# Deeper prefetch of the first adaLN modulation weights, using the split-weight buffers before their first use

A Trainium2 kernel in raw Bass, reviewed for correctness before it was run.

## The reference

~~~python
import math
import jax, jax.numpy as jnp
from jax import lax
import numpy as np
D_MODEL = 2048
BATCH = 1
SEQ = 256
DEPTH = 2
CHUNK = 64
Q_BLOCK = 128
EPS = 1e-6
DA_HEADS = 6
DA_QK = 64
DA_V = 128
MLA_HEADS = 6
MLA_Q_RANK = 512
MLA_KV_RANK = 256
MLA_NOPE = 128
MLA_ROPE = 64
MLA_V = 128
ROPE_THETA = 10000.0
SG_GROUPS = 4
SG_CH = 128
SG_LEN = 128
D_FF = 5632
CONV_W = 3
DA_WIDTH = DA_HEADS * DA_V
MLA_WIDTH = MLA_HEADS * MLA_V
SG_WIDTH = SG_GROUPS * SG_CH
D_MIX = DA_WIDTH + MLA_WIDTH + SG_WIDTH
SPLITS = (DA_HEADS * 2 * DA_QK, DA_HEADS * 2 * DA_QK, DA_WIDTH,
          MLA_Q_RANK, MLA_KV_RANK, MLA_ROPE, SG_WIDTH, SG_WIDTH)
IN_COLS = sum(SPLITS)
SPLIT_IDX = tuple(int(i) for i in np.cumsum(SPLITS)[:-1])
ALIBI_SLOPES = tuple(2.0 ** (-8.0 * (h + 1) / DA_HEADS) for h in range(DA_HEADS))
kernel_name = 'hymba_style_diffattn_mla_sgu_convffn_adaln'
def rms_norm(x, gain=None):
    xf = x.astype(jnp.float32)
    y = xf * lax.rsqrt(jnp.mean(xf * xf, axis=-1, keepdims=True) + EPS)
    if gain is not None:
        y = y * gain.astype(jnp.float32)
    return y.astype(x.dtype)
def rope_cos_sin(pos):
    half = MLA_ROPE // 2
    inv = ROPE_THETA ** (-jnp.arange(half, dtype=jnp.float32) / half)
    ang = pos.astype(jnp.float32)[..., None] * inv
    return jnp.cos(ang)[:, :, None, :], jnp.sin(ang)[:, :, None, :]
def apply_rope(x, cos, sin):
    xf = x.astype(jnp.float32)
    x1, x2 = jnp.split(xf, 2, axis=-1)
    return jnp.concatenate([x1 * cos - x2 * sin, x2 * cos + x1 * sin], axis=-1).astype(x.dtype)
def to_heads(t):
    return t.transpose(0, 2, 1, 3)
def chunk_causal_attention(qs, ks, v, coefs, alibi=None):
    B, H, S, _ = v.shape
    nb = S // Q_BLOCK
    scale = qs[0].shape[-1] ** -0.5
    key_chunk = jnp.arange(S) // CHUNK
    blocks = lambda t: t.reshape(B, H, nb, Q_BLOCK, t.shape[-1]).transpose(2, 0, 1, 3, 4)
    q_blocks = tuple(blocks(q) for q in qs)
    if alibi is not None:
        slopes, pos = alibi
        posf = pos.astype(jnp.float32)
        pos_blocks = posf.reshape(B, nb, Q_BLOCK).transpose(1, 0, 2)
    else:
        pos_blocks = jnp.zeros((nb, B, Q_BLOCK), jnp.float32)
    def step(args):
        qb, pb, ib = args
        q_chunk = (ib * Q_BLOCK + jnp.arange(Q_BLOCK)) // CHUNK
        mask = key_chunk[None, :] <= q_chunk[:, None]
        bias = 0.0
        if alibi is not None:
            dist = jnp.abs(pb[:, :, None] - posf[:, None, :])
            bias = -slopes[None, :, None, None] * dist[:, None]
        probs = 0.0
        for q_i, k_i, c_i in zip(qb, ks, coefs):
            s = jnp.einsum('bhqd,bhkd->bhqk', q_i, k_i).astype(jnp.float32) * scale + bias
            s = jnp.where(mask, s, -jnp.inf)
            probs = probs + c_i * jax.nn.softmax(s, axis=-1)
        return jnp.einsum('bhqk,bhkd->bhqd', probs.astype(v.dtype), v)
    out = lax.map(step, (q_blocks, pos_blocks, jnp.arange(nb)))
    return out.transpose(1, 2, 0, 3, 4).reshape(B, H, S, v.shape[-1])
def diff_attention(q, k, v, pos, slopes, q_gain, k_gain, lq1, lk1, lq2, lk2, head_gain, lam_init):
    B, S, _ = q.shape
    q = rms_norm(q.reshape(B, S, DA_HEADS, 2, DA_QK), q_gain)
    k = rms_norm(k.reshape(B, S, DA_HEADS, 2, DA_QK), k_gain)
    v = v.reshape(B, S, DA_HEADS, DA_V)
    lam = (jnp.exp(jnp.sum(lq1 * lk1)) - jnp.exp(jnp.sum(lq2 * lk2)) + lam_init).astype(jnp.float32)
    o = chunk_causal_attention(
        (to_heads(q[..., 0, :]), to_heads(q[..., 1, :])),
        (to_heads(k[..., 0, :]), to_heads(k[..., 1, :])),
        to_heads(v), (1.0, -lam), alibi=(slopes, pos))
    o = rms_norm(o, head_gain[:, None, :]) * (1.0 - lam_init)
    return o.transpose(0, 2, 1, 3).reshape(B, S, DA_WIDTH)
def latent_attention(q_a, kv_a, k_rope, cos, sin, q_a_gain, w_uq, kv_a_gain, w_ukv, q_gain, k_gain):
    B, S, _ = q_a.shape
    q = (rms_norm(q_a, q_a_gain) @ w_uq).reshape(B, S, MLA_HEADS, MLA_NOPE + MLA_ROPE)
    kv = (rms_norm(kv_a, kv_a_gain) @ w_ukv).reshape(B, S, MLA_HEADS, MLA_NOPE + MLA_V)
    k_nope, v = kv[..., :MLA_NOPE], kv[..., MLA_NOPE:]
    k_r = jnp.broadcast_to(k_rope[:, :, None, :], (B, S, MLA_HEADS, MLA_ROPE))
    k = jnp.concatenate([k_nope, k_r], axis=-1)
    q = rms_norm(q, q_gain)
    k = rms_norm(k, k_gain)
    q = jnp.concatenate([q[..., :MLA_NOPE], apply_rope(q[..., MLA_NOPE:], cos, sin)], axis=-1)
    k = jnp.concatenate([k[..., :MLA_NOPE], apply_rope(k[..., MLA_NOPE:], cos, sin)], axis=-1)
    o = chunk_causal_attention((to_heads(q),), (to_heads(k),), to_heads(v), (1.0,))
    return o.transpose(0, 2, 1, 3).reshape(B, S, MLA_WIDTH)
def spatial_gating(u, v, v_gain, w_s, b_s):
    B, S, _ = u.shape
    u = jax.nn.gelu(u).reshape(B, S, SG_GROUPS, SG_CH)
    v = rms_norm(jax.nn.gelu(v).reshape(B, S, SG_GROUPS, SG_CH), v_gain)
    v = v.reshape(B, S // SG_LEN, SG_LEN, SG_GROUPS, SG_CH)
    w = w_s * jnp.tril(jnp.ones((SG_LEN, SG_LEN), w_s.dtype))
    s = jnp.einsum('gts,bnsgc->bntgc', w, v) + b_s.T[None, None, :, :, None]
    return (u * s.reshape(B, S, SG_GROUPS, SG_CH)).reshape(B, S, SG_WIDTH)
def conv_ffn(h, w_up, conv_w, conv_b, w_down):
    a = h @ w_up
    S = a.shape[1]
    ap = jnp.pad(a, ((0, 0), (CONV_W - 1, 0), (0, 0)))
    y = conv_b + a * conv_w[CONV_W - 1]
    for j in range(CONV_W - 1):
        y = y + ap[:, j:j + S] * conv_w[j]
    g, val = jnp.split(y, 2, axis=-1)
    return (jax.nn.silu(g) * val) @ w_down
def setup_inputs(seed: int = 0) -> dict:
    key = jax.random.key(seed)
    keys = jax.random.split(key, 32)
    counter = [0]
    def nxt():
        k = keys[counter[0]]
        counter[0] += 1
        return k
    def nrm(shape, scale):
        return jax.random.normal(nxt(), shape, jnp.float32) * scale
    def gain(shape):
        return 1.0 + nrm(shape, 0.02)
    L, D = DEPTH, D_MODEL
    x = nrm((BATCH, SEQ, D), 1.0)
    c = nrm((BATCH, D), 1.0)
    offset = jax.random.randint(nxt(), (BATCH, 1), 0, 1024, jnp.int32)
    positions = offset + jnp.arange(SEQ, dtype=jnp.int32)[None, :]
    return {
        'x': x,
        'c': c,
        'positions': positions,
        'w_ada': nrm((L, D, 6 * D), 0.01),
        'b_ada': nrm((L, 6 * D), 0.01),
        'w_in': nrm((L, D, IN_COLS), D ** -0.5),
        'da_q_gain': gain((L, DA_QK)),
        'da_k_gain': gain((L, DA_QK)),
        'da_lq1': nrm((L, DA_QK), 0.1),
        'da_lk1': nrm((L, DA_QK), 0.1),
        'da_lq2': nrm((L, DA_QK), 0.1),
        'da_lk2': nrm((L, DA_QK), 0.1),
        'da_head_gain': gain((L, DA_HEADS, DA_V)),
        'mla_q_a_gain': gain((L, MLA_Q_RANK)),
        'mla_w_uq': nrm((L, MLA_Q_RANK, MLA_HEADS * (MLA_NOPE + MLA_ROPE)), MLA_Q_RANK ** -0.5),
        'mla_kv_a_gain': gain((L, MLA_KV_RANK)),
        'mla_w_ukv': nrm((L, MLA_KV_RANK, MLA_HEADS * (MLA_NOPE + MLA_V)), MLA_KV_RANK ** -0.5),
        'mla_q_gain': gain((L, MLA_NOPE + MLA_ROPE)),
        'mla_k_gain': gain((L, MLA_NOPE + MLA_ROPE)),
        'sg_v_gain': gain((L, SG_GROUPS, SG_CH)),
        'sg_w': nrm((L, SG_GROUPS, SG_LEN, SG_LEN), SG_LEN ** -0.5),
        'sg_b': gain((L, SG_GROUPS, SG_LEN)),
        'w_out': nrm((L, D_MIX, D), D_MIX ** -0.5),
        'ffn_w_up': nrm((L, D, 2 * D_FF), D ** -0.5),
        'ffn_conv_w': nrm((L, CONV_W, 2 * D_FF), CONV_W ** -0.5),
        'ffn_conv_b': nrm((L, 2 * D_FF), 0.01),
        'ffn_w_down': nrm((L, D_FF, D), D_FF ** -0.5),
    }
def reference(x, c, positions, w_ada, b_ada, w_in, da_q_gain, da_k_gain, da_lq1, da_lk1,
              da_lq2, da_lk2, da_head_gain, mla_q_a_gain, mla_w_uq, mla_kv_a_gain, mla_w_ukv,
              mla_q_gain, mla_k_gain, sg_v_gain, sg_w, sg_b, w_out, ffn_w_up, ffn_conv_w,
              ffn_conv_b, ffn_w_down):
    cond = jax.nn.silu(c)
    slopes = jnp.asarray(ALIBI_SLOPES, jnp.float32)
    cos, sin = rope_cos_sin(positions)
    for l in range(DEPTH):
        mod = (cond @ w_ada[l] + b_ada[l])[:, None, :]
        sh1, sc1, g1, sh2, sc2, g2 = jnp.split(mod, 6, axis=-1)
        h = rms_norm(x) * (1.0 + sc1) + sh1
        z = h @ w_in[l]
        da_q, da_k, da_v, q_a, kv_a, k_rope, sg_u, sg_v = jnp.split(z, SPLIT_IDX, axis=-1)
        lam_init = 0.8 - 0.6 * math.exp(-0.3 * l)
        out_a = diff_attention(da_q, da_k, da_v, positions, slopes, da_q_gain[l], da_k_gain[l],
                               da_lq1[l], da_lk1[l], da_lq2[l], da_lk2[l], da_head_gain[l], lam_init)
        out_b = latent_attention(q_a, kv_a, k_rope, cos, sin, mla_q_a_gain[l], mla_w_uq[l],
                                 mla_kv_a_gain[l], mla_w_ukv[l], mla_q_gain[l], mla_k_gain[l])
        out_c = spatial_gating(sg_u, sg_v, sg_v_gain[l], sg_w[l], sg_b[l])
        mix = jnp.concatenate([out_a, out_b, out_c], axis=-1) @ w_out[l]
        x = x + g1 * mix
        h = rms_norm(x) * (1.0 + sc2) + sh2
        x = x + g2 * conv_ffn(h, ffn_w_up[l], ffn_conv_w[l], ffn_conv_b[l], ffn_w_down[l])
    return x
_drawn_inputs = setup_inputs
def setup_inputs(seed=0):
    import zlib
    import numpy as np
    out = dict(_drawn_inputs(seed))
    spreads = {}
    factors = {'b_ada': 3.642,
     'da_q_gain': 8.0,
     'da_k_gain': 8.0,
     'da_lq1': 8.0,
     'da_lk1': 6.446,
     'da_lq2': 6.615,
     'da_lk2': 8.0,
     'da_head_gain': 8.0,
     'mla_q_a_gain': 8.0,
     'mla_kv_a_gain': 8.0,
     'mla_q_gain': 8.0,
     'mla_k_gain': 8.0,
     'sg_v_gain': 8.0,
     'sg_b': 8.0,
     'ffn_conv_b': 8.0}
    for name, (base, spread) in spreads.items():
        noise = np.random.default_rng([zlib.crc32(name.encode()), seed]).standard_normal(out[name].shape)
        drawn = base * np.exp(spread * noise) if base else spread * noise
        out[name] = __import__('jax').numpy.asarray(drawn.astype(out[name].dtype))
    for name, factor in factors.items():
        out[name] = (out[name] * factor).astype(out[name].dtype)
    return out
~~~

## The kernel before

This version passed the check below.

Parts that the change does not touch are left out, as marked.

~~~python
from collections import deque, namedtuple
from contextlib import ExitStack
import numpy as np
import concourse.bass as bass
from concourse import mybir
ALU = mybir.AluOpType
ACT = mybir.ActivationFunctionType
AX_X = mybir.AxisListType.X
F32 = mybir.dt.float32
F32R = mybir.dt.float32r
I32 = mybir.dt.int32
P = 128
D = 2048
S = 256
L = 2
KC = D // P
NH = 6
DA_QK = 64
SGG = 4
D_FF = 5632
EPS = 1e-6
ROPE_COL = 3072
LAM_INIT = [0.8 - 0.6 * float(np.exp(-0.3 * l)) for l in range(L)]
SLOPES = [2.0 ** (-8.0 * (h + 1) / NH) for h in range(NH)]
DA_SCALE = DA_QK ** -0.5
MLA_SCALE = 192 ** -0.5
KEYS = 384
C_ID, C_ONE, C_BLK, C_ROT, C_TRIL, C_MASK = (P * i for i in range(6))
C_SEL = C_MASK + KEYS
C_INV = C_SEL + 1
C_EPS = C_INV + 1
C_ROW2 = C_EPS + 1
C_ROW1 = C_ROW2 + 2 * (2 * NH - 2) + 2
C_N = C_ROW1 + 2 * (NH - 1) + 1
G_LAYER = 22
def gcol(l, what, i=0):
    at = {"qg": 0, "kg": 1, "hg": 2, "qa": 8, "kva": 12, "mqn": 14, "mqr": 15, "mkn": 16, "mkr": 17, "sgv": 18}
    return KC + G_LAYER * l + at[what] + i
COL_BADA = KC + G_LAYER * L
COL_CONV = COL_BADA + 96 * L
FFC = 2 * D_FF // P
N_COLS = COL_CONV + 4 * FFC * L
PASS_BLOCKS = (8, 8, 6)
N_BLOCKS = sum(PASS_BLOCKS)
LAST_DOWN = (len(PASS_BLOCKS) - 1, 7)
UNIT = 1024
SUM_LAG, TURN_LAG = 3, 2
UP_SHARE, DOWN_SHARE = 0.75, 1.35
RAWS, SPLITS, ADAS = 4, 4, 5
N_FIRST = 2 + L
N_SMALL = L * (8 + 6 + 4 + 1 + 1 + 4) + 2
J_N1, J_QA, J_KVA, J_DAQ, J_DAK, J_MK, J_MQ, J_O, J_N2 = range(9)
SUBS = {J_N1: 16, J_QA: 2, J_KVA: 1, J_DAQ: 3, J_DAK: 3, J_MK: 3, J_MQ: 6, J_O: 3, J_N2: 16}
R_DA, R_MQ, R_SG, R_N = 0, 24, 36, 44
DAQ_PAIRS, DAK_PAIRS, DAV_PAIRS = (0, 1, 2), (3, 4, 5), (6, 7, 8)
QA_PAIRS, KVA_PAIR, SGU_PAIRS, SGV_PAIRS = (9, 10), 11, (12, 13), (14, 15)
TOKEN_PAIRS = DAV_PAIRS + SGV_PAIRS
TWO_PAIRS = DAQ_PAIRS + DAK_PAIRS
EARLY_PAIRS = DAQ_PAIRS + DAK_PAIRS + DAV_PAIRS + (KVA_PAIR,)
SPREAD_FROM = (QA_PAIRS[1], QA_PAIRS[1])
LATE_PAIRS = QA_PAIRS + SGV_PAIRS + SGU_PAIRS + ("kr",)
BATCHES = [(0, (0, 1, 2, 3, 8, 9, 10, 11)), (0, (4, 5, 6, 7, 12, 13, 14, 15))]
BATCHES += [(l, tuple(range(8 * v, 8 * v + 8))) for l in range(L) for v in range(6) if (l, v) >= (0, 2)]
N_BATCH = len(BATCHES)
VECTOR_HALVES = (5, 7, 9, 10, 11, 12, 13, 14, 15, 16, 17, 19, 21, 22, 23)
def mixed_batch(b):
    return 2 * b not in VECTOR_HALVES and 2 * b + 1 in VECTOR_HALVES
def ring_order(b):
    if mixed_batch(b):
        return [8 * b + 4 * (1 - x % 2) + x // 2 for x in range(8)]
    return list(range(8 * b, 8 * b + 8))
RING = [g for b in range(N_BATCH) for g in ring_order(b)]
PLACE = {g: x for x, g in enumerate(RING)}
def part_at(m):
    return 4 * RING[m // 4] + m % 4
def load_of(part):
    return 4 * PLACE[part // 4] + part % 4
Unit = namedtuple("Unit", "what l i b k0 kt first last ph")
def win_phase(l, pair):
    return 1 if l == 0 and pair in EARLY_PAIRS else 0
def added(l, j):
    return j == J_N2 or (j == J_N1 and l > 0)
class Plan:
    def __init__(self):
        self.steps, self.units = [], []
        self.queue, self.second = deque(), deque()
        self.ada_g, self.ada_debt, self.ada_rate, self.turns = 0, 0.0, 0.0, []
        self.hold, self.ada_part, self.sums, self.weight = False, 0, [], 1
        self.pace, self.pace_debt = 1.0, 0.0
        self.build()
        self.place_splits()
        self.tables()
    def add(self, *t):
        self.steps.append(t)
    def burst(self):
        g = RING[self.ada_g]
        self.add("ab", g)
        for q in range(4):
            m = 4 * self.ada_g + q + ADAS
            if m < 4 * 8 * N_BATCH:
                self.add("ald", m)
        if g % 8 == (3 if mixed_batch(g // 8) else 7):
            self.add("acopy", g // 8)
            self.turns.append([1, g // 8])
        self.ada_g += 1
    def vector_part(self):
        m = 4 * self.ada_g + self.ada_part
        self.add("av", m)
        if m + ADAS < 32 * N_BATCH:
            self.add("ald", m + ADAS)
        self.ada_part += 1
        if self.ada_part == 4:
            g = RING[self.ada_g]
            self.ada_part, self.ada_g = 0, self.ada_g + 1
            if g % 4 == 3:
                self.sums.append([SUM_LAG, g // 8, g % 8 // 4])
    def tick(self, by=1):
        for due in (self.turns, self.sums):
# ... lines 119 to 124 left out
        while self.sums and self.sums[0][0] <= 0:
            _, b, d = self.sums.pop(0)
            assert not self.turns
            self.add("asum", b, d)
            if d == 1 and not mixed_batch(b):
                self.add("acopy", b)
                self.turns.append([TURN_LAG, b])
    def vector_next(self):
        return self.ada_g < 8 * N_BATCH and RING[self.ada_g] // 4 in VECTOR_HALVES
    def half_begins(self):
        return self.ada_part == 0 and RING[self.ada_g] % 4 == 0
    def ada(self, share):
        had = len(self.turns)
        self.tick()
        self.ada_debt += self.ada_rate * share * (self.weight if self.vector_next() else 1)
        if self.hold or self.ada_g >= min(self.ada_end, 8 * N_BATCH):
            return
        if self.vector_next():
            if self.ada_debt >= 0.25 and not (self.sums and self.half_begins()):
                self.ada_debt -= 0.25
                self.vector_part()
        elif self.ada_debt >= 1 and not self.sums and not (RING[self.ada_g] % 8 == 0 and (had or self.turns)):
            self.ada_debt -= 1
            self.burst()
    def ada_over(self, batches, slots):
        self.ada_end = 8 * batches
        self.ada_rate = (self.ada_end - self.ada_g - self.ada_part / 4) / slots
# ... lines 152 to 204 left out
    def items(self, l, what, ks):
        ks = list(ks)
        for n, k in enumerate(ks):
            self.add("T", l, what, k)
            self.add("H", l, what, k)
# ... lines 210 to 212 left out
    def item_groups(self, l, what, ks, per):
        ks = list(ks)
        groups = []
        for n, k in enumerate(ks):
            if n % per == 0:
                groups.append([])
            groups[-1] += [("T", l, what, k), ("H", l, what, k)]
            if n:
                groups[-1].append(("L", l, what, ks[n - 1]))
        groups[-1].append(("L", l, what, ks[-1]))
        return groups
    def stats(self, l, j):
        n = SUBS[j]
        groups = [[("sq", l, j, 0)]]
        for v in range(n):
            groups.append([("ms", l, j, v), ("sq", l, j, v + 1) if v + 1 < n else ("root", l, j)])
        groups.append([("inv", l, j)])
        return groups
    def heads(self, l, first, n, space):
        at = {}
        for x in range(n):
            i = first + x
            stages = [[("score", l, i), ("max", l, i)], [("exp", l, i)], [("prob", l, i)], [], [("pt", l, i), ("ptc", l, i)],
                      [("val", l, i), ("ocopy", l, i)]]
            if i >= NH:
                stages.append([("olo", l, i)])
            elif i + 2 < NH:
                stages[5].append(("bias", l, i + 2))
            for s_, toks in enumerate(stages):
                at.setdefault(x * space + s_, []).append((-s_, toks))
        return [[t for _, toks in sorted(at.get(s_, []), key=lambda a: a[0]) for t in toks] for s_ in range(max(at) + 1)]
    def build(self):
        for m in range(ADAS):
            self.add("ald", m)
        self.ada_end = 16
        self.add("pc")
        self.burst()
        for k2 in range(KC // 2):
            self.add("px", k2)
        self.burst()
        for k in range(KC):
            self.add("sq", 0, J_N1, k)
            self.add("ms", 0, J_N1, k)
            if k in (4, 9, 14):
                self.burst()
# ... lines 258 to 266 left out
        for n in range(4):
            self.items(0, "n1", (2 * n, 2 * n + 1))
            self.add("first", min(n + 1, SPLITS))
        a, b = EARLY_PAIRS[:2]
        order = [(a, 0), (b, 0), (a, 4), (b, 4)] + [(pair, k0) for pair in EARLY_PAIRS[2:] for k0 in (0, 4)]
        for n, (pair, k0) in enumerate(order):
            if n == 2:
                self.ada_over(2, len(order) - 4)
# ... lines 275 to 466 left out
    EVACS = ("copy", "addz", "res", "tot", "krcopy", "ukvcopy", "uqcopy")
# ... lines 468 to 578 left out
    def tables(self):
# ... lines 580 to 634 left out
        self.taker = {v: ("padd", (*key[:2], key[2] // 2)) if added(*key[:2]) and key[2] < 14 else ("ms", key)
                      for (kind, key), v in self.n.items() if kind == "sq"}
        self.win_units = [max(u for u, x in enumerate(self.units) if x.what in ("win", "kr") and x.l == l) + 1
                          for l in range(L)]
        self.items_before, n = {}, 0
        for t in self.steps:
            if t[0] == "L":
                n += 1
            elif t[0] == "sgsq":
                self.items_before[t] = n
                m = self.steps.index(("sgsum", t[1]))
                assert not any(x[0] in ("T", "Tsg", "L", "tot") for x in self.steps[self.steps.index(t):m]), "T is in use"
TURN = 2 * float(np.pi)
ROUND = 1.5 * 2.0 ** 23
TURN_PARTS = (6.28125, round((TURN - 6.28125) * 2 ** 21) / 2 ** 21, TURN - 6.28125 - round((TURN - 6.28125) * 2 ** 21) / 2 ** 21)
PI_ = 3.1415925
CPITCH = 40
def bass_trunk(nc, consts, x, c, positions, w_ada, b_ada, w_in, da_q_gain, da_k_gain, da_lq1, da_lk1,
# ... lines 653 to 657 left out
    with ExitStack() as ctx:
        def sem(name):
            return ctx.enter_context(nc.semaphore(name))
        base = nc.sbuf_base
        arena = ctx.enter_context(nc.sbuf_tensor("arena", [P, 52 * 1024 - 256], F32))
        at = [(base + 31) // 32 * 32]
        end = at[0] + (52 * 1024 - 256) * 4
        def place(name, cols, dt=F32, offset=None):
            if offset is None:
                offset = at[0]
                at[0] += (cols * 4 + 31) // 32 * 32
                assert at[0] <= end, (name, at[0], end)
            return nc.alloc_sbuf_tensor_at(name, [P, cols], dt, offset=offset), offset
        raw, _ = place("raw", RAWS * UNIT)
        whi, _ = place("whi", SPLITS * UNIT, F32R)
        wlo, _ = place("wlo", SPLITS * UNIT, F32R)
        ada, _ = place("ada", ADAS * 1024)
        xT, _ = place("xT", KC * S)
        hx, o_h = place("hx", KC * 2 * S, F32R)
        mx, o_m = place("mx", KC * 2 * S, F32R)
        z, _ = place("z", 32 * S, offset=o_m)
        xs, _ = place("xs", 2 * D, offset=o_m)
        o_v = o_h + 4 * 8 * 2 * S
        rows, _ = place("rows", 11 * P, offset=o_v)
        wsr, _ = place("wsr", L * 512, offset=o_v + 4 * 11 * P)
        posi, _ = place("posi", S + 2, I32, offset=o_v + 4 * (11 * P + L * 512))
        lamr, _ = place("lamr", L * 4 * DA_QK, offset=o_v + 4 * (11 * P + L * 512 + 264))
        ang, _ = place("ang", 2 * S, offset=o_v + 4 * (11 * P + L * 512 + 264 + 512))
        mqk, _ = place("mqk", NH * 2 * S, offset=o_h)
        mqr, _ = place("mqr", 3 * S, offset=o_h + 4 * 12 * 2 * S)
        mkr, _ = place("mkr", 3 * S, offset=o_h + 4 * (12 * 2 * S + 3 * S))
        xo, _ = place("xo", 2 * D, offset=o_h)
        o_s = at[0]
        sc_s, _ = place("sc_s", 2 * 2 * KEYS)
        pr, _ = place("pr", 2 * KEYS)
        pt, _ = place("pt", 2 * KEYS)
        yg, _ = place("yg", 2 * S, offset=o_s)
        yv, _ = place("yv", 2 * S, offset=o_s + 4 * 2 * S)
        acc, _ = place("acc", 2 * 512)
        biasb, _ = place("biasb", 2 * KEYS)
# ... lines 698 to 711 left out
        r, _ = place("r", 4 * S)
        T, _ = place("T", 4 * S)
        ya, _ = place("ya", 256)
        stat, _ = place("stat", 2 * 16)
        sml, _ = place("sml", 64)
        rt_tmp, _ = place("rt_tmp", S)
        sqa = r[:, 2 * S:4 * S]
        rtok, _ = place("rtok", R_N)
        bank = [ctx.enter_context(nc.psum_tensor(f"bank{i}", [P, 512], F32)) for i in range(8)]
        B_ADA = bank[4]
        def ch(t, k, n=1):
            return t[:, k * S:(k + n) * S]
        def hi(t, k):
            return t[:, 2 * k * S:(2 * k + 1) * S]
        def lo(t, k):
            return t[:, (2 * k + 1) * S:(2 * k + 2) * S]
        def both(t, k):
            return t[:, 2 * k * S:(2 * k + 2) * S]
        def mq_(h):
            return mqk[:, 2 * h * S:(2 * h + 1) * S]
        def mk_(h):
            return mqk[:, (2 * h + 1) * S:(2 * h + 2) * S]
        def two_of(v, y):
            return mqk[:, 4 * v * S:4 * (v + 1) * S].rearrange("p (h a n) -> p h a n", h=2, a=2)[:, :, y, :]
        def latent_v(h):
            return 22 + h if h < 2 else 16 + h
        def mixed(k):
            return both(mx, 3 + k) if k < NH else both(hx, k - NH) if k < 2 * NH else both(mx, k)
        ITEM_TO = {"n1": (hx, 0), "n2": (hx, 0), "qa": (hx, 6), "kva": (hx, 10), "da": (mx, 3), "sg": (mx, 12)}
        ident, ones, blk = con[:, C_ID:C_ID + P], con[:, C_ONE:C_ONE + P], con[:, C_BLK:C_BLK + P]
        halves, one = con[:, C_BLK:C_BLK + P:64], con[:, C_ONE:C_ONE + 1]
        rot, tril = con[:, C_ROT:C_ROT + P], con[:, C_TRIL:C_TRIL + P]
        mask = con[:, C_MASK:C_MASK + KEYS]
        w_loaded = [sem(f"w_loaded{i}") for i in range(RAWS)]
        ada_loaded = [sem(f"ada_loaded{i}") for i in range(ADAS)]
        x_loaded, first_loaded, small_loaded, stored = (
            sem("x_loaded"), sem("first_loaded"), sem("small_loaded"), sem("stored"))
        unit_done, filled, ada_used, mod_turned, sub_done = (
            sem("unit_done"), sem("filled"), sem("ada_used"), sem("mod_turned"), sem("sub_done"))
        hi_ready, emptied_act, sq_ready, t_high, ya_ready = (
            sem("hi_ready"), sem("emptied_act"), sem("sq_ready"), sem("t_high"), sem("ya_ready"))
        exp_done, mh_ready, tap_ready, silu_done, sg_act = (
            sem("exp_done"), sem("mh_ready"), sem("tap_ready"), sem("silu_done"), sem("sg_act"))
        lam_exp, cond_silu, trig_done = sem("lam_exp"), sem("cond_silu"), sem("trig_done")
        lo_ready, emptied_dve, t_ready, t_low, mod_ready = (
            sem("lo_ready"), sem("emptied_dve"), sem("t_ready"), sem("t_low"), sem("mod_ready"))
        inv_done, cond_ready, dve_order, max_ready, p_ready = (
            sem("inv_done"), sem("cond_ready"), sem("dve_order"), sem("max_ready"), sem("p_ready"))
        tap_done, rope_in, sg_dve, lam_sum, ang_ready, dist_ready = (
            sem("tap_done"), sem("rope_in"), sem("sg_dve"), sem("lam_sum"), sem("ang_ready"), sem("dist_ready"))
        part_mixed, part_summed, sq_added = sem("part_mixed"), sem("part_summed"), sem("sq_added")
        a_ready, a_high, a_low, bias_half, bias_ready = (
            sem("a_ready"), sem("a_high"), sem("a_low"), sem("bias_half"), sem("bias_ready"))
        R_AT = {J_N1: 0, J_N2: 0, J_O: 0, J_QA: 1, J_KVA: 2, J_DAK: 3, J_MK: 3}
        JOB_W = {J_N1: (P, S, D, None), J_N2: (P, S, D, None), J_QA: (P, S, 512, None), J_KVA: (P, S, 256, None),
                 J_DAQ: (P, 24, DA_QK, R_DA), J_DAK: (2 * NH, S, DA_QK, None), J_MK: (NH, S, 192, None),
                 J_MQ: (P, 12, 192, R_MQ), J_O: (NH, S, P, None)}
        def roots(j):
            rows_, w, _, keep = JOB_W[j]
            return r[0:rows_, R_AT[j] * S:R_AT[j] * S + w] if keep is None else rtok[:, keep:keep + w]
        def batch_of(l, vec):
            return 6 * l + vec + 1
# ... lines 774 to 807 left out
        def _(sp):
            sp.dma_start(xs[:, 0:2 * D].rearrange("p (t d) -> p t d", t=2),
                         x.rearrange("(t p) d -> p t d", p=P)).then_inc(x_loaded, 16)
            def load(dst, src):
                sp.dma_start(dst, src).then_inc(small_loaded, 16)
                loads.append(1)
            loads = []
            for l in range(L):
# ... lines 816 to 831 left out
                         ffn_conv_w[l, v].rearrange("(k p) -> k p", p=P))
                load(rows[0:FFC, (6 + 4 * l) * P:(7 + 4 * l) * P], ffn_conv_b[l].rearrange("(k p) -> k p", p=P))
                load(wsr[:, l * 512:(l + 1) * 512].rearrange("p (g s) -> p g s", g=SGG),
                     sg_w[l].rearrange("g t s -> t g s"))
                load(bs[:, l * 512:(l + 1) * 512], sg_b[l:l + 1].rearrange("a g t -> a (g t)").to_broadcast([P, 512]))
                for v, t in enumerate((da_lq1, da_lk1, da_lq2, da_lk2)):
                    a = (4 * l + v) * DA_QK
                    load(lamr[:, a:a + DA_QK], t[l:l + 1, :].to_broadcast([P, DA_QK]))
            load(posi[:, 0:S], positions.to_broadcast([P, S]))
            with nc.allow_non_contiguous_dma(reason="256 positions, one per partition"):
                load(posi[:, S:S + 2], positions.rearrange("a (t p) -> p (a t)", p=P))
            assert len(loads) == N_SMALL, len(loads)
            sp.wait_ge(ada_used, 4 * 8 - 2)
            for u, x_ in enumerate(units):
                l, k0, kt, width = x_.l, x_.k0, x_.kt, 256
                if x_.what == "win":
                    w, c0 = w_in[l], x_.i * 256 + 64 * (x_.i >= SGU_PAIRS[0])
                elif x_.what == "kr":
                    w, c0, width = w_in[l], ROPE_COL, 64
                elif x_.what == "ukv":
                    w, c0, width = mla_w_ukv[l], x_.i * 512, 512
                elif x_.what == "uq":
                    w, c0, width = mla_w_uq[l], x_.i * 384, 384
                elif x_.what == "wout":
                    w, c0 = w_out[l], x_.i * 256
                elif x_.what == "up":
                    w, c0 = ffn_w_up[l], x_.i * 256 + x_.b * D_FF
                else:
                    w, c0, k0 = ffn_w_down[l], x_.i * 256, k0 + 2 * sum(PASS_BLOCKS[:x_.b])
                a = (u % RAWS) * UNIT
                if u >= RAWS:
                    sp.wait_ge(lo_ready, u - RAWS + 1)
                sp.dma_start(raw[:, a:a + kt * width].rearrange("p (k n) -> p k n", k=kt),
                             w[k0 * P:(k0 + kt) * P, c0:c0 + width].rearrange("(k p) n -> p k n", p=P)).then_inc(
                                 w_loaded[u % RAWS], 16)
            for q in range(4):
                wait_emptied(sp, ("fin", 2 * q + 1))
                c0, c1 = q * (D // 4), (q + 1) * (D // 4)
                sp.dma_start(out[:, c0:c1].rearrange("(t p) d -> p t d", p=P),
                             xo[:, 0:2 * D].rearrange("p (t d) -> p t d", t=2)[:, :, c0:c1]).then_inc(stored, 16)
            sp.wait_ge(stored, 16 * 4)
        @block.gpsimd
        def _(pool):
            for t in steps:
                if t[0] == "ald":
                    m = t[1]
                    part, s_ = part_at(m), m % ADAS
                    l, groups = BATCHES[part // 32]
                    if m >= ADAS:
                        if ("part", m - ADAS) in num:
                            pool.wait_ge(ada_used, num["part", m - ADAS] + 1)
                        else:
                            pool.wait_ge(part_mixed, num["vpart", m - ADAS] + 1)
                    if 32 <= m < 32 + ADAS:
                        pool.wait_ge(w_loaded[(m - 31) // 2], 16)
                    kt, width, c0, k0 = 4, 256, groups[part // 4 % 8] * 256, part % 4 * 4
                    if part // 16 in VECTOR_HALVES:
                        kt, width, c0, k0 = 1, 1024, groups[part // 16 % 2 * 4] * 256, part % 16
                    pool.dma_start(ada[:, s_ * 1024:(s_ + 1) * 1024].rearrange("p (k n) -> p k n", k=kt),
                                   w_ada[l, k0 * P:(k0 + kt) * P, c0:c0 + width].rearrange("(k p) n -> p k n", p=P)
                                   ).then_inc(ada_loaded[s_], 16)
                elif t[0] == "bias":
                    l, h = t[1:]
                    n = num["bias", t[1:]]
                    b = biasb[:, (h % 2) * KEYS:(h % 2 + 1) * KEYS]
                    if n == 0:
                        pool.wait_ge(dist_ready, 1)
                    if n >= 2:
                        wait_emptied(pool, ("sc", *((l, h - 2) if h >= 2 else (l - 1, h + NH - 2)), 1))
                    pool.tensor_scalar(b, dist[:, 0:KEYS], -SLOPES[h], None, ALU.mult).then_inc(bias_half, 1)
                    pool.wait_ge(bias_half, n + 1)
                    pool.tensor_tensor(b, b, mask, ALU.add).then_inc(bias_ready, 1)
                elif t[0] == "padd":
                    l, j, p = t[1:]
                    n, n0 = num["padd", t[1:]], num["sq", (l, j, 2 * p)]
                    two = sq[:, 0:1024].rearrange("p (y n) -> p y n", y=2)[:, :, 0:S]
                    dst = sqa.rearrange("p (y n) -> p y n", y=2)
                    pool.wait_ge(sq_ready, n0 + 2)
                    if p == 0:
                        pool.tensor_copy(dst, two).then_inc(sq_added, 1)
                    else:
                        pool.wait_ge(sq_added, n)
                        pool.tensor_tensor(dst, dst, two, ALU.add).then_inc(sq_added, 1)
        @block.tensor
        def _(pe):
# ... lines 917 to 925 left out
            def take(key):
                if plan.before[key] is not None:
                    wait_emptied(pe, plan.before[key])
                return bank[plan.bank[key]]
            waited = set()
            def input_ready(x, k):
# ... lines 932 to 934 left out
                if x.what in ("win", "kr"):
                    if ("win", x.l, 0, k) not in waited or x.what == "win":
                        pe.wait_ge(t_low, num["item", (x.l, "n1", k)] + 1)
                elif x.what == "up":
# ... lines 939 to 948 left out
            for t in steps:
# ... lines 950 to 985 left out
                elif kind == "ukvmm":
                    l, v, u = t[1:]
                    o = (u % SPLITS) * UNIT
                    pe.wait_ge(t_low, num["item", (l, "kva", 1)] + 1)
                    pe.wait_ge(lo_ready, u + 1)
                    for x_ in range(4):
                        b = take((kind, l, v, x_))
                        for k in range(2):
                            if x_ < 2:
                                a = o + k * 512 + x_ * 256
                                i_ = three(b[:, 0:S], whi[:, a:a + P], wlo[:, a:a + P], hi(hx, 10 + k), lo(hx, 10 + k),
                                           k == 0, k == 1)
                            else:
                                def v_(w):
                                    return w[:, o + k * 512:o + (k + 1) * 512].rearrange("p (h n) -> p h n", h=2)[:, :, P:256]
                                ca = 2 * (10 + k) * S + (x_ - 2) * P
                                mm(b[:, 0:S], hx[:, ca:ca + P], v_(whi), k == 0, False)
                                mm(b[:, 0:S], hx[:, ca:ca + P], v_(wlo), False, False)
                                i_ = mm(b[:, 0:S], hx[:, ca + S:ca + S + P], v_(whi), False, k == 1)
                        i_.then_inc(unit_done if x_ == 3 else filled, 1)
                elif kind == "uqmm":
# ... lines 1007 to 1009 left out
                    for y in range(3):
                        b = take((kind, l, v, y))
                        for k in range(4):
                            o = ((u + k // 2) % SPLITS) * UNIT
                            a = o + (2 * (k % 2) + y) * P if y < 2 else o + 4 * P + (k % 2) * P
                            i_ = three(b[:, 0:S], whi[:, a:a + P], wlo[:, a:a + P], hi(hx, 6 + k), lo(hx, 6 + k),
                                       k == 0, k == 3)
                        if y < 2:
                            i_.then_inc(filled, 1)
                        else:
                            i_.then_inc(unit_done, 2)
                elif kind == "ab":
                    g = t[1]
                    batch, i = g // 8, g % 8
                    if g == 0:
                        pe.wait_ge(cond_ready, 1)
                    elif i == 0:
                        pe.wait_ge(mod_ready, batch)
                    for q in range(4):
                        m = load_of(4 * g + q)
                        s_ = m % ADAS
                        pe.wait_ge(ada_loaded[s_], 16 * (m // ADAS + 1))
                        for j in range(4):
                            a = (4 * q + j) * CPITCH + 7 - i
                            i_ = mm(B_ADA[32 * j:32 * j + 32, 0:256], condz[:, a:a + 32],
                                    ada[:, s_ * 1024 + j * 256:s_ * 1024 + (j + 1) * 256], i == 0 and q == 0,
                                    i == 7 and q == 3)
                        i_.then_inc(ada_used, 1)
                elif kind == "asum":
                    batch, d = t[1:]
                    pe.wait_ge(part_mixed, num["vpart", load_of(32 * batch + 16 * d + 15)] + 1)
                    if d == 0:
                        pe.wait_ge(mod_ready, batch)
                    for x_ in range(4):
                        i, a = 4 * d + x_, 0 + x_ * 256
                        i_ = mm(B_ADA[32 * x_:32 * x_ + 32, 0:256], onez[:, 7 - i:39 - i], acc[:, a:a + 256], d == 0, d == 1)
                    i_.then_inc(part_summed, 1)
                elif kind == "aturn":
# ... lines 1048 to 1218 left out
        def _(act):
# ... lines 1220 to 1226 left out
            for t in steps:
                kind = t[0]
                if kind == "hi":
                    u = t[1]
                    act.wait_ge(w_loaded[u % RAWS], 16 * (u // RAWS + 1))
                    if u >= SPLITS:
                        act.wait_ge(unit_done, u - SPLITS + 1)
                    for src, dst in split_views(u, whi):
                        i_ = copy(dst, src)
# ... lines 1236 to 1240 left out
                elif kind == "acopy":
                    b_ = t[1]
                    for d in range(2):
                        if 2 * b_ + d in VECTOR_HALVES:
                            act.wait_ge(part_summed, num["asum", (b_, d)] + 1)
                        else:
                            act.wait_ge(ada_used, num["part", load_of(32 * b_ + 16 * d + 15)] + 1)
                    if b_:
                        act.wait_ge(mod_turned, b_)
# ... lines 1250 to 1374 left out
                elif kind == "pc":
                    wait_emptied(act, ("pc", 0))
                    act.activation(sml[:, 32:48], cols[:, 0:KC], ACT.Silu).then_inc(cond_silu, 1)
                elif kind == "lambdas":
                    act.wait_ge(lam_sum, 1)
                    act.activation(sml[:, 4:8], sml[:, 0:4], ACT.Exp).then_inc(lam_exp, 1)
                elif kind == "places":
                    act.wait_ge(ang_ready, 1)
# ... lines 1383 to 1390 left out
        def _(dve):
# ... lines 1392 to 1396 left out
            def lambdas():
                for l in range(L):
                    tt(sml[:, 50 + l:51 + l], g_(l, "qg"), g_(l, "kg"), ALU.mult)
                    order.after(tt(sml[:, 52 + l:53 + l], g_(l, "mqn"), g_(l, "mkn"), ALU.mult))
                for l in range(L):
                    a = cols[:, gcol(l, "hg"):gcol(l, "hg") + NH]
                    order.after(ts(a, a, 1.0 - LAM_INIT[l], None, ALU.mult))
                lv = lamr[:, 0:L * 4 * DA_QK].rearrange("p (a b d) -> p a b d", b=2, d=DA_QK)
                order.after(tt(lv[:, :, 0, :], lv[:, :, 0, :], lv[:, :, 1, :], ALU.mult))
                dve.tensor_reduce(sml[:, 0:4], lv[:, :, 0, :], AX_X, ALU.add).then_inc(lam_sum, 1)
                dve.wait_ge(lam_exp, 1)
                for l in range(L):
                    order.after(tt(sml[:, 8 + l:9 + l], sml[:, 5 + 2 * l:6 + 2 * l], sml[:, 4 + 2 * l:5 + 2 * l],
                                   ALU.subtract))
                    order.after(ts(sml[:, 8 + l:9 + l], sml[:, 8 + l:9 + l], -LAM_INIT[l], None, ALU.add))
            def places():
                dve.tensor_copy(sml[:, 48:50], posi[:, S:S + 2])
                order.after(dve.tensor_copy(ang[:, 0:S], posi[:, 0:S]))
                ts(dist[:, 0:P], ang[:, 0:P], sml[:, 48:49], None, ALU.subtract)
                order.after(ts(dist[:, P:KEYS], ang[:, 0:S], sml[:, 49:50], None, ALU.subtract))
                order.after(stt(dist[:, 0:KEYS], dist[:, 0:KEYS], -1.0, dist[:, 0:KEYS], ALU.mult, ALU.max))
                dve.engine_nop().then_inc(dist_ready, 1)
                order.after(ts(ang[:, 0:S], ang[:, 0:S], con[:, C_INV:C_INV + 1], None, ALU.mult))
                order.after(ts(rt_tmp[:, 0:S], ang[:, 0:S], 1.0 / TURN, ROUND, ALU.mult, ALU.add))
                order.after(ts(rt_tmp[:, 0:S], rt_tmp[:, 0:S], -ROUND, None, ALU.add))
                for part in TURN_PARTS:
                    order.after(stt(ang[:, 0:S], rt_tmp[:, 0:S], -part, ang[:, 0:S], ALU.mult, ALU.add))
                order.after(ts(ang[:, 0:S], ang[:, 0:S], PI_, -PI_, ALU.min, ALU.max))
                order.after(stt(rt_tmp[:, 0:S], ang[:, 0:S], -1.0, ang[:, 0:S], ALU.mult, ALU.max))
                ts(ang[:, S:2 * S], rt_tmp[:, 0:S], -1.0, TURN / 4, ALU.mult, ALU.add).then_inc(ang_ready, 1)
                dve.wait_ge(trig_done, 2)
            def rotate(a, b, key):
                tt(rt_tmp[:, 0:S], b, sin[:, 0:S], ALU.mult)
                order.after(tt(a, a, cos[:, 0:S], ALU.mult))
                return tt(a, a, rt_tmp[:, 0:S], ALU.add)
            dve.memset(condz[:, 0:KC * CPITCH], 0.0).then_inc(dve_order, 1)
            order.n += 1
            order.after(dve.memset(onez[:, 0:CPITCH], 0.0))
            order.after(dve.memset(onez[:, 7:8], 1.0))
            for t in steps:
                kind = t[0]
                if kind == "av":
                    m = t[1]
                    n, s_, q = num["vpart", m], m % ADAS, part_at(m) % 16
                    dve.wait_ge(ada_loaded[s_], 16 * (m // ADAS + 1))
                    if n:
                        dve.wait_ge(part_mixed, n)
                    if q == 0 and n >= 16:
                        dve.wait_ge(part_summed, n // 16)
                    w_, c_ = ada[:, s_ * 1024:(s_ + 1) * 1024], sml[:, 32 + q:33 + q]
                    a_ = acc[:, 0:1024]
                    if q == 0:
                        ts(a_, w_, c_, None, ALU.mult).then_inc(part_mixed, 1)
                    else:
                        stt(a_, w_, c_, a_, ALU.mult, ALU.add).then_inc(part_mixed, 1)
                    continue
                if kind == "lo":
                    u = t[1]
                    dve.wait_ge(hi_ready, u + 1)
                    for (src, dst), (_, high) in zip(split_views(u, wlo), split_views(u, whi)):
                        i_ = tt(dst, src, high.bitcast(F32), ALU.subtract)
                    i_.then_inc(lo_ready, 1)
# ... lines 1459 to 1523 left out
                elif kind == "onep":
                    l, part, k0, k1 = t[1:]
                    m0 = 96 * l + 16 * part + 16
                    dve.wait_ge(mod_ready, batch_of(l, part + 1) if k0 or k1 == 16 else 1)
                    order.after(ts(sml[:, 16 + k0:16 + k1], mod[:, m0 + k0:m0 + k1], 1.0, None, ALU.add))
                elif kind == "T":
# ... lines 1530 to 1534 left out
                    if what in ("n1", "n2"):
                        j = J_N1 if what == "n1" else J_N2
                        dve.wait_ge(inv_done, num["inv", (l, j)] + 1)
                        stt(to, ch(xT, k), sml[:, 16 + k:17 + k], roots(j), ALU.mult, ALU.mult).then_inc(t_ready, 1)
                    elif what in ("qa", "kva"):
                        j = J_QA if what == "qa" else J_KVA
# ... lines 1541 to 1583 left out
                elif kind == "dakmul":
                    l, v = t[1:]
                    b = wait_full(dve, ("dak", l, v))
                    a = ch(z, NH + 2 * v, 2)
                    stt(a, a, sml[:, 50 + l:51 + l], b[:, :], ALU.mult, ALU.mult).then_inc(emptied_dve, 1)
                elif kind == "mkmul":
                    l, v = t[1:]
# ... lines 1591 to 1625 left out
                elif kind == "max":
                    l, i = t[1:]
                    ns, o, st = (2 if i < NH else 1), (i % 2) * 2 * KEYS, (i % 2) * 16
                    n = num["max", t[1:]]
                    bb = [wait_full(dve, ("sc", l, i, s_)) for s_ in range(ns)]
                    dve.wait_ge(inv_done, num["inv", (l, J_DAQ if i < NH else J_MQ)] + 1)
                    if i < NH:
# ... lines 1633 to 1680 left out
                elif kind == "pc":
# ... lines 1682 to 1687 left out
                    dve.tensor_copy(condz[:, 0:KC * CPITCH].rearrange("p (k m) -> p k m", m=CPITCH)[:, :, 7],
                                    sml[:, 32:48]).then_inc(cond_ready, 1)
                elif kind == "px":
                    b = wait_full(dve, t)
# ... lines 1692 to 1709 left out
_INS = ['x', 'c', 'positions', 'w_ada', 'b_ada', 'w_in', 'da_q_gain', 'da_k_gain', 'da_lq1', 'da_lk1', 'da_lq2',
# ... lines 1711 to 1732 left out
def kernel(**inputs):
# ... lines 1734 to 1737 left out
    for name in ['consts'] + _INS:
# ... lines 1739 to 1742 left out
        args.append(nc.dram_tensor(f"in_{name}_dram", a.shape, mybir.dt.from_np(a.dtype), kind="ExternalInput").ap())
    args.append(nc.dram_tensor("out_0_dram", (S, D), F32, kind="ExternalOutput").ap())
# ... lines 1745 to 1748 left out
~~~

## The change

The adaLN weight parts of the first batch stream through a ring of five 4 KiB-per-partition slots, so few loads are in flight at kernel start. The split buffers `whi` and `wlo` are idle at that point. The change lays eight extra slots over them, as `first_ada`, and cycles the early parts of batch 0 through all thirteen. It queues the first 37 loads at the head of the gpsimd stream, returns to the five-slot ring before the weight units need the split buffers, and keeps slot, predecessor and turn number in precomputed tables.

~~~diff
--- before.py
+++ after.py
@@ -46,8 +46,9 @@
 UNIT = 1024
 SUM_LAG, TURN_LAG = 3, 2
 UP_SHARE, DOWN_SHARE = 0.75, 1.35
 RAWS, SPLITS, ADAS = 4, 4, 5
+FIRSTS = 2 * SPLITS
 N_FIRST = 2 + L
 N_SMALL = L * (8 + 6 + 4 + 1 + 1 + 4) + 2
 J_N1, J_QA, J_KVA, J_DAQ, J_DAK, J_MK, J_MQ, J_O, J_N2 = range(9)
 SUBS = {J_N1: 16, J_QA: 2, J_KVA: 1, J_DAQ: 3, J_DAK: 3, J_MK: 3, J_MQ: 6, J_O: 3, J_N2: 16}
@@ -70,8 +71,21 @@
         return [8 * b + 4 * (1 - x % 2) + x // 2 for x in range(8)]
     return list(range(8 * b, 8 * b + 8))
 RING = [g for b in range(N_BATCH) for g in ring_order(b)]
 PLACE = {g: x for x, g in enumerate(RING)}
+def ada_slots():
+    slots = []
+    for m in range(32 * N_BATCH):
+        x = m % (ADAS + FIRSTS)
+        slots.append(ADAS + x if x < FIRSTS and m < 32 - ADAS else m % ADAS)
+    before, turn, last, count = [], [], {}, {}
+    for m, s_ in enumerate(slots):
+        before.append(last.get(s_))
+        count[s_] = count.get(s_, 0) + 1
+        turn.append(count[s_])
+        last[s_] = m
+    return slots, before, turn
+ADA_SLOT, ADA_BEFORE, ADA_TURN = ada_slots()
 def part_at(m):
     return 4 * RING[m // 4] + m % 4
 def load_of(part):
     return 4 * PLACE[part // 4] + part % 4
@@ -96,9 +110,9 @@
         g = RING[self.ada_g]
         self.add("ab", g)
         for q in range(4):
             m = 4 * self.ada_g + q + ADAS
-            if m < 4 * 8 * N_BATCH:
+            if 4 * 8 + ADAS <= m < 4 * 8 * N_BATCH:
                 self.add("ald", m)
         if g % 8 == (3 if mixed_batch(g // 8) else 7):
             self.add("acopy", g // 8)
             self.turns.append([1, g // 8])
@@ -241,9 +255,9 @@
             for s_, toks in enumerate(stages):
                 at.setdefault(x * space + s_, []).append((-s_, toks))
         return [[t for _, toks in sorted(at.get(s_, []), key=lambda a: a[0]) for t in toks] for s_ in range(max(at) + 1)]
     def build(self):
-        for m in range(ADAS):
+        for m in range(4 * 8 + ADAS):
             self.add("ald", m)
         self.ada_end = 16
         self.add("pc")
         self.burst()
@@ -668,11 +682,12 @@
                 at[0] += (cols * 4 + 31) // 32 * 32
                 assert at[0] <= end, (name, at[0], end)
             return nc.alloc_sbuf_tensor_at(name, [P, cols], dt, offset=offset), offset
         raw, _ = place("raw", RAWS * UNIT)
-        whi, _ = place("whi", SPLITS * UNIT, F32R)
+        whi, o_w = place("whi", SPLITS * UNIT, F32R)
         wlo, _ = place("wlo", SPLITS * UNIT, F32R)
         ada, _ = place("ada", ADAS * 1024)
+        first_ada, _ = place("first_ada", FIRSTS * 1024, offset=o_w)
         xT, _ = place("xT", KC * S)
         hx, o_h = place("hx", KC * 2 * S, F32R)
         mx, o_m = place("mx", KC * 2 * S, F32R)
         z, _ = place("z", 32 * S, offset=o_m)
@@ -720,8 +735,11 @@
         bank = [ctx.enter_context(nc.psum_tensor(f"bank{i}", [P, 512], F32)) for i in range(8)]
         B_ADA = bank[4]
         def ch(t, k, n=1):
             return t[:, k * S:(k + n) * S]
+        def ada_part(m):
+            s_ = ADA_SLOT[m]
+            return ada[:, s_ * 1024:(s_ + 1) * 1024] if s_ < ADAS else first_ada[:, (s_ - ADAS) * 1024:(s_ - ADAS + 1) * 1024]
         def hi(t, k):
             return t[:, 2 * k * S:(2 * k + 1) * S]
         def lo(t, k):
             return t[:, (2 * k + 1) * S:(2 * k + 2) * S]
@@ -742,9 +760,9 @@
         halves, one = con[:, C_BLK:C_BLK + P:64], con[:, C_ONE:C_ONE + 1]
         rot, tril = con[:, C_ROT:C_ROT + P], con[:, C_TRIL:C_TRIL + P]
         mask = con[:, C_MASK:C_MASK + KEYS]
         w_loaded = [sem(f"w_loaded{i}") for i in range(RAWS)]
-        ada_loaded = [sem(f"ada_loaded{i}") for i in range(ADAS)]
+        ada_loaded = [sem(f"ada_loaded{i}") for i in range(ADAS + FIRSTS)]
         x_loaded, first_loaded, small_loaded, stored = (
             sem("x_loaded"), sem("first_loaded"), sem("small_loaded"), sem("stored"))
         unit_done, filled, ada_used, mod_turned, sub_done = (
             sem("unit_done"), sem("filled"), sem("ada_used"), sem("mod_turned"), sem("sub_done"))
@@ -840,9 +858,9 @@
             load(posi[:, 0:S], positions.to_broadcast([P, S]))
             with nc.allow_non_contiguous_dma(reason="256 positions, one per partition"):
                 load(posi[:, S:S + 2], positions.rearrange("a (t p) -> p (a t)", p=P))
             assert len(loads) == N_SMALL, len(loads)
-            sp.wait_ge(ada_used, 4 * 8 - 2)
+            sp.wait_ge(ada_used, 4 * 8 - 4)
             for u, x_ in enumerate(units):
                 l, k0, kt, width = x_.l, x_.k0, x_.kt, 256
                 if x_.what == "win":
                     w, c0 = w_in[l], x_.i * 256 + 64 * (x_.i >= SGU_PAIRS[0])
@@ -874,23 +892,23 @@
         def _(pool):
             for t in steps:
                 if t[0] == "ald":
                     m = t[1]
-                    part, s_ = part_at(m), m % ADAS
+                    part, before = part_at(m), ADA_BEFORE[m]
                     l, groups = BATCHES[part // 32]
-                    if m >= ADAS:
-                        if ("part", m - ADAS) in num:
-                            pool.wait_ge(ada_used, num["part", m - ADAS] + 1)
+                    if before is not None:
+                        if ("part", before) in num:
+                            pool.wait_ge(ada_used, num["part", before] + 1)
                         else:
-                            pool.wait_ge(part_mixed, num["vpart", m - ADAS] + 1)
+                            pool.wait_ge(part_mixed, num["vpart", before] + 1)
                     if 32 <= m < 32 + ADAS:
                         pool.wait_ge(w_loaded[(m - 31) // 2], 16)
                     kt, width, c0, k0 = 4, 256, groups[part // 4 % 8] * 256, part % 4 * 4
                     if part // 16 in VECTOR_HALVES:
                         kt, width, c0, k0 = 1, 1024, groups[part // 16 % 2 * 4] * 256, part % 16
-                    pool.dma_start(ada[:, s_ * 1024:(s_ + 1) * 1024].rearrange("p (k n) -> p k n", k=kt),
+                    pool.dma_start(ada_part(m).rearrange("p (k n) -> p k n", k=kt),
                                    w_ada[l, k0 * P:(k0 + kt) * P, c0:c0 + width].rearrange("(k p) n -> p k n", p=P)
-                                   ).then_inc(ada_loaded[s_], 16)
+                                   ).then_inc(ada_loaded[ADA_SLOT[m]], 16)
                 elif t[0] == "bias":
                     l, h = t[1:]
                     n = num["bias", t[1:]]
                     b = biasb[:, (h % 2) * KEYS:(h % 2 + 1) * KEYS]
@@ -1026,14 +1044,14 @@
                     elif i == 0:
                         pe.wait_ge(mod_ready, batch)
                     for q in range(4):
                         m = load_of(4 * g + q)
-                        s_ = m % ADAS
-                        pe.wait_ge(ada_loaded[s_], 16 * (m // ADAS + 1))
+                        part = ada_part(m)
+                        pe.wait_ge(ada_loaded[ADA_SLOT[m]], 16 * ADA_TURN[m])
                         for j in range(4):
                             a = (4 * q + j) * CPITCH + 7 - i
                             i_ = mm(B_ADA[32 * j:32 * j + 32, 0:256], condz[:, a:a + 32],
-                                    ada[:, s_ * 1024 + j * 256:s_ * 1024 + (j + 1) * 256], i == 0 and q == 0,
+                                    part[:, j * 256:(j + 1) * 256], i == 0 and q == 0,
                                     i == 7 and q == 3)
                         i_.then_inc(ada_used, 1)
                 elif kind == "asum":
                     batch, d = t[1:]
@@ -1436,15 +1454,15 @@
             for t in steps:
                 kind = t[0]
                 if kind == "av":
                     m = t[1]
-                    n, s_, q = num["vpart", m], m % ADAS, part_at(m) % 16
-                    dve.wait_ge(ada_loaded[s_], 16 * (m // ADAS + 1))
+                    n, q = num["vpart", m], part_at(m) % 16
+                    dve.wait_ge(ada_loaded[ADA_SLOT[m]], 16 * ADA_TURN[m])
                     if n:
                         dve.wait_ge(part_mixed, n)
                     if q == 0 and n >= 16:
                         dve.wait_ge(part_summed, n // 16)
-                    w_, c_ = ada[:, s_ * 1024:(s_ + 1) * 1024], sml[:, 32 + q:33 + q]
+                    w_, c_ = ada_part(m), sml[:, 32 + q:33 + q]
                     a_ = acc[:, 0:1024]
                     if q == 0:
                         ts(a_, w_, c_, None, ALU.mult).then_inc(part_mixed, 1)
                     else:
~~~

## The check

The check is the build for the chip, then a run in the instruction-level simulator with its race detector on. The run must end, and the outputs must be finite and agree with the reference within bounds. The ways it can end:

A. it passes
B. a data race: two accesses to the same memory (SBUF, PSUM or DRAM) that nothing orders, a PSUM bank conflict among them
C. a semaphore race: a wait that different increments can meet, or an increment or clear that is not ordered with a wait and can change what the wait sees
D. deadlock or hang: instructions wait on each other for ever, whether the build finds the cycle, the simulator stops, or the run times out
E. NaN or inf turns up in an output or on the way
F. wrong values: finite, but they differ from the reference by more than the check allows
G. a read of memory that was never written or still holds another tile's data, or an access out of bounds
H. the build refuses the kernel: no space, an operand or instruction that the hardware rules do not allow, or a check of the builder such as low-precision accumulation
I. the chip stops the program with an error

## The review, before the run

**Slot table.** With `ADAS + FIRSTS` = 13, the table gives:
- m=0..7 take slots 5..12, and m=8..12 take 3,4,0,1,2.
- m=13..20 take 5..12 again, and m=21..25 take 1,2,3,4,0.
- m=26 takes slot 5.
- From m=27 on, `m < 32 - ADAS` is false, so the slot is m%5.

The predecessors are 13→0 up to 20→7, then 21→11, 22→12, 23→8, 24→9, 25→10 and 26→13. After those come 27→22, 28→23, 29→24, 30→25 and 31→21. From m=32 the predecessor is m-5, which is the old ring.

**Slot reuse.** Pool waits `ada_used >= num["part", before] + 1` before overwriting a slot. PE raises `ada_used` on the last matmul of each part. Two loads of one slot are therefore never in flight together, and `16 * ADA_TURN[m]` on that slot's own semaphore is unambiguous. PE and DVE read the same table. DVE parts begin in batch 2 (m >= 64), where only the five `ada` slots occur.

**Overlay on `whi`/`wlo`: the place deserving the least trust.** `whi` and `wlo` are placed back to back, 4096 fp32 columns each, both multiples of 32 bytes. Eight slots of 1024 columns from `o_w` cover exactly those two and stop before `ada`.

The last part in the overlay is m=26, whose consumption brings `ada_used` to 27. SP now waits `4 * 8 - 4` = 28 before it issues any unit load. ACT's `hi` waits `w_loaded[u % RAWS]`, and DVE's `lo` waits `hi_ready`. The chain is PE read, `ada_used`, SP, unit DMA, `w_loaded`, ACT write, `hi_ready`, DVE write. It covers all eight overlay slots. Relaxing 30 to 28 is sound because m=27..31 live in `ada`. SP's unit loads go to `raw`, which is not overlaid.

**Load coverage.** The prologue emits m=0..36. `burst` emits only m >= 37, and the first such burst is `ada_g` = 8, q=0, m=37. Bursts 0..7 would emit 5..36, now suppressed. There is no gap and no duplicate. `vector_part` is unchanged and starts later.

**Deadlock.** The 37 loads now precede every `bias` and `padd` in Pool's queue.
- Loads up to 36 need `ada_used` up to 32, plus `w_loaded[0..2]`.
- `ada_used` needs bursts 0..7, whose inputs are these loads and `cond_ready`. Layer 0's J_N1 squares go straight to `ms`, because `added` is false there, so no `padd` is needed.
- `w_loaded[0..2]` needs only `ada_used` >= 28, and the first four units have no `lo_ready` wait.
- Each load depends on an earlier part, which PE consumes in order. The waits are not monotone (13 for m=22, then 9 for m=23), which is harmless.
- `bias` feeds attention scores long after this point.

**Queue depth.** At most 13 SWDGE loads are outstanding. Each has 512 one-KiB runs, about 32 data descriptors per engine, so roughly 430 per engine and direction. The Trainium skill's "Debugging Trainium Hangs" gives 16 KiB per partition of descriptor carveout. At 16 bytes each that is about a thousand per partition, so this fits.

**Semaphores.** There are eight more, and the visible total is near 70.

**Types and shapes.** `first_ada` is F32 like `ada`, so the `ab` matmuls keep their dtype. ACT and DVE rewrite the region through F32R views before any split matmul reads it. `ada_part(m)` returns an access pattern, and slicing and rearranging one is done elsewhere in this code. The local `ada_part` does not touch the Plan attribute of that name.

**Numerics.** The matmuls, their order and the accumulate flags on `B_ADA` are unchanged.

**Residual doubt.** `place_splits` and lines 258–266 are not shown. They could depend on step positions shifted by the hoisted loads, or touch the split buffers early. Nothing visible suggests either.

Chances: A 89%, B 4%, C 1%, D 3%, E 0.5%, F 1%, G 0.5%, H 1%, I 0%.

Forecast: A

## The result

The version passed the check. It also gave the right result on a Trainium2 chip.

## Which parts matter

Each of these was run through the same check:

- the change without its part at lines 844 to 884 (from `sp.wait_ge(ada_used, 4 * 8 - 2)`) of the kernel before: passed the check

## Why

**The result.** The version passed the check and gave the right result on the chip, so the question is which lines hold the risky places.

**The aliased region.** `first_ada` is placed at `offset=o_w` with `FIRSTS * 1024` = 8192 columns. That is exactly `whi` (4096) plus `wlo` (4096), and it ends where `ada` begins.

`ada_slots` gives overlay slots to m=0..7, 13..20 and 26, and to no part from m=27 on. PE's `i_.then_inc(ada_used, 1)` for m=26 brings the count to 27. `sp.wait_ge(ada_used, 4 * 8 - 4)` waits for 28, so SP issues no unit load before every overlay part has been read.

ACT's first writes into `whi` wait `w_loaded[u % RAWS]`, and DVE's into `wlo` wait `hi_ready`. Both therefore follow SP's wait. A threshold of 26 would not cover m=26.

**The part at lines 844 to 884.** That part holds SP's threshold and also Pool's predecessor wait. With it left out, SP waits for 30, Pool waits for part `m - ADAS` before each load from m=5 on, and the run also passed. Part m-5 is never earlier than the predecessor in the table, and PE reads batch 0 in order, so the old Pool wait is strict enough. Neither the relaxation from 30 to 28 nor `ADA_BEFORE` is therefore needed for correctness here. With the old Pool wait, though, at most five loads are unread at a time, so the table is what lets Pool run up to thirteen ahead. What either gains in time is not shown.

**Slot turns.** Slot 5 is filled by m=0, 13 and 26, turns 1, 2 and 3. PE waits `16 * ADA_TURN[m]` on that slot's own semaphore. Before a refill, Pool waits `num["part", before] + 1`, with `before` from the same table: m=13 waits for `ada_used` 1 and m=26 for 14. No slot has two loads in flight.

Keeping the old `16 * (m // ADAS + 1)` would have asked slot 10 for 32 at m=5, while it can hold only 16 then. The m=18 load that would add the rest waits for that PE read, so PE would never proceed.

**The seam back to five slots.** m=27..31 take slots 2, 3, 4, 0, 1, with predecessors 22, 23, 24, 25, 21. From m=32 the predecessor is m-5 again. The old `m - ADAS` would have named 26 for m=31, while slot 1 was last filled by 21. That is a later part, so the old wait is stricter, not unsafe.

**Coverage.** `build` queues m=0..36, and `burst` adds only `4 * 8 + ADAS <= m`. The first eight bursts used to add 5..36, and the ninth begins at 37. Leaving the old condition would have queued those parts twice.

**Progress.** Pool's hoisted queue stops last at m=36, which waits for `ada_used` 32, m=31's read. It also waits `w_loaded[2]`, which needs only SP's 28, because units 0 to 3 have no `lo_ready` wait. Of Pool's loads, PE's bursts 0..7 need only m=0..31, so nothing they read stands behind that stop in Pool's order. `padd` and `bias` come later in the queue. The visible `added` is false for `J_N1` at layer 0, so the first norm needs no `padd`.

**Not settled.** `place_splits` and some lines of `build` are left out above. That they suit the hoisted order rests on the passing runs, not on visible lines. Whether the deeper prefetch is faster is not shown either.

## On a chip

The chip run gave the right result, so issuing thirteen GpSimd loads before the first slot wait worked there at least once. A simulator pass alone leaves open whether they fit the descriptor space on the Pool queue; the Trainium skill's "Debugging Trainium Hangs" lists too many descriptors for its 16 KiB per partition as a cause of hangs. No run shown tests how much room remains.

## The review in hindsight

The forecast was right. The step that decided it was enumerating `ADA_SLOT`, which showed that "The last part in the overlay is m=26, whose consumption brings `ada_used` to 27". Setting that beside the new wait of 28 closed the main hazard, the rewrite of `whi` and `wlo` under parts still being read.

The pass of the full change, which waits for 28, agrees with the remark that relaxing the threshold "is sound". The review did not say that the relaxation, and Pool's wait on `before`, could be dropped; the run without lines 844 to 884 shows that they can be dropped together.

The predecessor list across the seam and the load coverage up to m=36 were also worked with numbers, and they hold when counted again. The doubt about `place_splits` and lines 258–266 was fair, since those lines are left out, and it was kept small for lack of visible evidence.

The semaphore estimate, "near 70", is slightly high: the lists shown count 63. Nothing turned on it.

## What to carry to other kernels

When idle buffers are lent to another stream at kernel start, find the last item that uses the loan and compare its completion count with the wait that lets the owner begin. When a ring changes size partway, list slot, predecessor and turn for the items on both sides of the seam, and check that loads and readers take slot and turn from one table and that each refill waits at least for its predecessor's read. When loads are hoisted to the head of a queue, check that the suppressed later emissions leave no gap or duplicate, and that no hoisted wait depends on work behind it in the same queue.
